# A change to a kernel

A Trainium2 kernel in raw Bass. Each change is traced through the code before it is run; then its result is given, and at the end why.

## The inputs

From the reference program:

~~~python
D_MODEL = 1024
BATCH = 1
SEQ = 256
DEPTH = 1
HEAD_DIM = 64
POOL_WIDTH = D_MODEL // 4
POOL_WINDOWS = (2, 4, 8, 16)
POOL_GROUPS = len(POOL_WINDOWS)
POOL_GROUP_DIM = POOL_WIDTH // POOL_GROUPS
ATTN_WIDTH = D_MODEL - POOL_WIDTH
ATTN_HEADS = ATTN_WIDTH // HEAD_DIM
DILATION_CFG = ((128, 1), (512, 4), (2048, 16))
N_DIL = len(DILATION_CFG)
HEADS_PER_DIL = ATTN_HEADS // N_DIL
ATTN_OUT_WIDTH = HEADS_PER_DIL * HEAD_DIM
IN_PROJ_WIDTH = POOL_WIDTH + 3 * ATTN_WIDTH
OUT_PROJ_WIDTH = POOL_WIDTH + ATTN_OUT_WIDTH
ROT_DIM = HEAD_DIM // 4
ROPE_THETA = 500000.0
D_FF = 11 * D_MODEL // 4
CONV_WIDTH = 3
BLOCK = 128
NORM_EPS = 1e-6
N_MOD = 6
DEPTH_2 = 2
ROPE_THETA_2 = 10000.0
Q_BLOCK = 128
A_HEADS = 8
A_HEAD_DIM = 64
IDX_HEADS = 8
IDX_DIM = 64
DSA_TOPK_MAX = 256
B_HEADS = 8
B_HEAD_DIM = 64
MOBA_BLOCK = 256
MOBA_TOPK = 3
MOBA_Q_CHUNK = 16
EVEN_IN_COLS = int(sum(EVEN_COLS))
EVEN_SPLITS = tuple(int(c) for c in np.cumsum(EVEN_COLS)[:-1])
C_HEADS = 16
def setup_inputs(seed=0):
    out = dict(first_inputs(seed))
    for name, value in second_inputs(seed + 1).items():
        if name != "x":
            out[name + "_2"] = value
    return out
def setup_inputs(seed=0):
    import zlib
    import numpy as np
    out = dict(_drawn_inputs(seed))
    spreads = {}
    factors = {'b_pool': 3.189,
     'conv_b': 4.742,
     'attn_norm_2': 3.709,
     'ffn_norm_2': 8.0,
     'final_norm_2': 2.838,
     'mla_q_norm_2': 8.0,
     'mla_kv_norm_2': 8.0,
     'peer_w_q_2': 3.669,
     'peer_sub_keys_2': 3.68,
     'peer_u_2': 4.106,
     'peer_v_2': 3.675}
    for name, (base, spread) in spreads.items():
        noise = np.random.default_rng([zlib.crc32(name.encode()), seed]).standard_normal(out[name].shape)
        drawn = base * np.exp(spread * noise) if base else spread * noise
        out[name] = __import__('jax').numpy.asarray(drawn.astype(out[name].dtype))
    for name, factor in factors.items():
        out[name] = (out[name] * factor).astype(out[name].dtype)
    return out
~~~

## The kernel

This version passes the check below. Parts that the changes do not touch are left out, as marked.

~~~python
import numpy as np
import concourse.bass as bass
from concourse import mybir
from contextlib import ExitStack
F32 = mybir.dt.float32
U32 = mybir.dt.uint32
I32 = mybir.dt.int32
ALU = mybir.AluOpType
ACT = mybir.ActivationFunctionType
AX = mybir.AxisListType
D = 1024
NEG = -1.0e30
LOW = -3.0e38
EPS = 1e-6
D_FF = 2816
NG = 16
NW = 6
NB = 6
PACE = (296.0, 216.3, 243.3)
C_ID, C_MASK, C_FREQ, C_SGN, C_IOTA, C_END = 0, 128, 1152, 1264, 1376, 1392
PROJ = {
    "win": (D, [(512 * i, 512) for i in range(5)]),
    "hyi": (D, [(0, 512), (512, 128), (640, 512), (1152, 72), (1224, 512), (1736, 512), (2248, 512)]),
    "hyo": (D, [(0, 512), (512, 512)]),
    "mli": (D, [(0, 512), (512, 512), (1024, 32)]),
    "muq": (768, [(512 * i, 512) for i in range(3)]),
    "mkv": (256, [(512 * i, 512) for i in range(4)]),
# ... lines 28 to 33 stand in the diff
def by_vector(l, t, hd, j):
    return j % 2 == 1 and (hd < 4 and not ((l, t) == (0, 0) and hd < 2) or (l, t) == (1, 1))
ROUNDS = [(l, tile, hd) for l in range(2) for tile in range(2) for hd in range(8)]
def order():
    steps = []
    def put(*step):
        steps.append(step)
    def ada():
        for i in range(12):
            put("ada", i, 0)
            yield
            put("ada", i, 1)
            if i not in (0, 4, 8, 10):
                put("total", i - 1)
            if i in (9, 11):
                yield
            if i in (3, 7, 9, 11):
                put("total", i)
                for n in range({3: 0, 7: 6, 9: 8, 11: 10}[i], i + 1):
                    put("finish", n)
            elif i in (5, 6):
                put("finish", i - 1)
            yield
    def projection(name, tiles):
        K, cols = PROJ[name[0]]
        for c in range(len(cols)):
            for k0 in range(0, K // 128, 4):
                for t in tiles:
                    put("mm", name, tiles, c, k0, t)
                    yield 0.85 * min(4, K // 128 - k0)
            for t in tiles:
                put("evac", name, c, t)
    def attention(name, units, cost):
        for u in range(units + 2):
            if u < units:
                put("score", name, u)
            if 1 <= u <= units:
# ... lines 71 to 76 left out
    mods = ada()
    for _ in range(8):
# ... lines 79 to 82 left out
    win = projection(("win",), (0, 1))
    next(win)
    put("mod", "x1")
    put("angles")
    for n, _ in enumerate(win, 1):
# ... lines 88 to 92 left out
    for n, _ in enumerate(attention(("a1",), 8, 1.0)):
# ... lines 94 to 98 left out
    put("wout")
# ... lines 100 to 103 left out
    put("up", 0, 0)
# ... lines 105 to 107 left out
    for ch in range(11):
        put("up", ch, 1)
        if 1 <= ch <= 5:
            next(mods)
        if ch == 5:
            put("gfold")
    put("warm")
    for c in range(2):
        for k in range(22):
            put("down", 0, c, k)
# ... lines 118 to 123 left out
    def down_later():
        for c, ks in ((1, range(8, 22)), (1, range(8)), (0, range(22))):
            for k in ks:
                put("down", 1, c, k)
                yield
    later = down_later()
    for _ in range(14):
        next(later)
    def hybrid(t):
# ... lines 133 to 141 left out
        yield from projection(("hyi", t), (t,))
# ... lines 143 to 148 left out
        yield from projection(("hyo", t), (t,))
    def mla(t):
# ... lines 151 to 158 left out
        yield from projection(("mli", t), (t,))
        put("sq", f"m{t}q")
        put("sq", f"m{t}kv")
        yield 1.0
        put("norm", f"m{t}q")
        put("norm", f"m{t}kv")
        put("lin", t)
        yield from projection(("muq", t), (t,))
        yield from projection(("mkv", t), (t,))
# ... lines 168 to 172 left out
        yield from projection(("mlo", t), (t,))
    def choose(t, l):
# ... lines 175 to 182 left out
        put("keys", t, l)
        def pick(g):
            for part, units in enumerate((3.0, 3.0, 2.5, 2.5, 2.5, 2.5, 0.5)):
                put("pick", t, l, g, part)
                yield units
        picking = iter(())
        for g in range(4):
            for k0 in (0, 4):
                put("mm", ("wq", t, l), (t,), g, k0, t)
                yield 3.4
                for _, units in zip(range(4), picking):
                    yield units
# ... lines 195 to 198 left out
        else:
            left.append(picking)
# ... lines 201 to 203 left out
    for now, past in zip(ROUNDS + [None], [None] + ROUNDS):
        if now == (1, 1, 1):
            waiting = waiting + [("hold",)]
        for j in range(16):
            if now:
                experts.append(waiting + [("u", *now, j)])
                waiting = []
            if past:
                experts.append(waiting + [("v", *past, j)])
# ... lines 213 to 215 left out
    at = [0]
    def upto(n):
        while at[0] < min(n, len(experts)):
            steps.extend(experts[at[0]])
            at[0] += 1
    def together(until, total, *slow):
        first, spent = at[0], 0.0
        for gen in slow:
            for units in gen:
                spent += units or 1.0
# ... lines 226 to 228 left out
    for _ in hy:
        if steps[-1][0] in ("score", "turn", "value"):
            for _ in zip(range(2), later):
# ... lines 232 to 259 left out
def program(nc, a, out):
    ctx = ExitStack()
    with ctx:
        def sb(name, cols, dt=F32):
            return ctx.enter_context(nc.sbuf_tensor(name, [128, cols], dt))
# ... lines 265 to 268 left out
        xs = sb("xs", 2 * D)
        hs = sb("hs", 2 * D)
        hTs = sb("hTs", 8 * 256)
        gains = sb("gains", 3 * D)
        tabs = sb("tabs", 4 * 112)
        small = sb("small", 512)
        wring = sb("wring", NW * 2048)
        gring = sb("gring", NG * D)
# ... lines 277 to 285 left out
        w_landed = [sem(f"w_landed{i}") for i in range(NW + len(HELD))]
# ... lines 287 to 292 left out
        w_read = sem("w_read")
        vec, ada_read, ms_done, h_ready, x_ready, roped, top_ready, angle, gains_free, ones_ready = (
            sem(n) for n in ("vec", "ada_read", "ms_done", "h_ready", "x_ready", "roped", "top_ready", "angle",
                             "gains_free", "ones_ready"))
        gate_in, chosen, dotted, weighted, y_added, row_added = (
            sem(n) for n in ("gate_in", "chosen", "dotted", "weighted", "y_added", "row_added"))
        sq_done, rt_done, exp_done, silu_exp, sin_done, ffn_act, gate_exp, act_done, diag_ready = (
            sem(n) for n in ("sq_done", "rt_done", "exp_done", "silu_exp", "sin_done", "ffn_act", "gate_exp",
                             "act_done", "diag_ready"))
        summed = sem("summed")
        held = sem("held")
        ident = consts[:, C_ID:C_ID + 128]
        def mask(g, t):
            return consts[:, C_MASK + 256 * g + 128 * (1 - t):C_MASK + 256 * g + 256]
        iota = consts[:, C_IOTA:C_IOTA + 16]
        freq = consts[:, C_FREQ:C_FREQ + 112]
        sgn = consts[:, C_SGN:C_SGN + 112]
        x = [xs[:, D * t:D * (t + 1)] for t in range(2)]
        h = [hs[:, D * t:D * (t + 1)] for t in range(2)]
        hT = hTs[:, :].rearrange("p (k s) -> p k s", k=8)
        late = [gains[:, D * i:D * (i + 1)] for i in range(3)]
        norm_cols = small[:, 368:392]
        cc = tabs[:, 0:224].rearrange("p (t c) -> p t c", t=2)
        ss = tabs[:, 224:448].rearrange("p (t c) -> p t c", t=2)
# ... lines 317 to 322 stand in the diff
        gain = late + [gring[:, 13 * D:14 * D]]
        cw = keep[:, 0:128]
        crow = keep[0:8, 128:256]
        cwT = keep[:, 256:344]
        cwT_and_norms = keep[:, 256:368]
        ones = keep[:, 384:512]
        cT8 = small[:, 0:8]
        cact = small[:, 12:20]
        mod = gring[:, 0:6 * D]
        sh_m, sc_m, gt_m, sh_f, sc_f, gt_f = (mod[:, D * i:D * (i + 1)] for i in range(6))
        poolB = gring[:, 6 * D:8 * D].rearrange("p (s g t) -> p s g t", s=2, g=4)
        bp = gring[:, 8 * D:8 * D + 512]
        wp = gring[0:64, 8 * D + 512:8 * D + 768].rearrange("p (g c) -> p g c", g=4)
        accs = [gring[:, 12 * D + 512 * i:12 * D + 512 * i + 512] for i in range(2)]
        proj = keep[:, 1024:6144].rearrange("p (t c) -> p t c", t=2)
        cat = hs[:, 0:1024].rearrange("p (t c) -> p t c", t=2)
        mixT = hs[0:64, 1024:2048].rearrange("p (g t) -> p g t", g=4)
        qkT = work[:, 3072:6144].rearrange("p (b s) -> p b s", b=12)
        angb = work[:, 0:1120].rearrange("p (b t c) -> p b t c", b=5, t=2)
        ybuf = work[:, 3072:5120].rearrange("p (t c) -> p t c", t=2)
        gT = keep[:, 512:512 + 22 * 256].rearrange("p (j s) -> p j s", j=22)
        conv = [work[:, 1024 + 512 * i:1024 + 512 * (i + 1)] for i in range(4)]
        pj = work[:, 3072:5632]
        kT6 = keep[:, 0:1536].rearrange("p (b s) -> p b s", b=6)
# ... lines 347 to 367 left out
        norm_n = {s[1]: n for s, n in counted(("xnorm", "norm")).items() if s[0] == "norm"}
        h_n = {s[1]: n for n, s in enumerate((s for s in steps if s[0] == "mod" or (
            s[0] == "norm" and (s[1][0] in "hcm" or s[1][:3] == "fin"))), 1)}
        x_n = {s[1]: n for s, n in counted(("add",)).items()}
        unit_n = {s[1:]: n for s, n in counted(("score",)).items()}
        chosen_n = {s[1:4]: n for s, n in counted(("pick",)).items() if s[4] == 6}
        chosen_n = {key: n // 7 for key, n in chosen_n.items()}
        gather_n = {s: n - 1 for s, n in counted(("u", "v")).items()}
        gathers = [s for s in steps if s[0] in "uv"]
        dot_n = {s[1:]: n for s, n in counted(("u",)).items()}
        sum_n = {s[1:]: n for n, s in enumerate((s for s in steps if s[0] == "v" and not by_vector(*s[1:])), 1)}
        add_n = {s[1:]: n for n, s in enumerate((s for s in steps if s[0] == "v" and by_vector(*s[1:])), 1)}
        first_sum, last_sum, last_add = set(), set(), {}
        for tile in ((0, 0), (0, 1), (1, 0), (1, 1)):
            sums = [key for key in sum_n if key[0:2] == tile]
            first_sum.add(sums[0])
            last_sum.add(sums[-1])
            last_add[tile] = ([sum_n[sums[-1]]], [n for key, n in add_n.items() if key[0:2] == tile])
        round_n = {r: n for n, r in enumerate(ROUNDS, 1)}
        last_of = [("v", l, t, 7, 15) for l, t in ((0, 0), (0, 1), (1, 0), (1, 1))]
        y_n = {(s[1], s[2]): n for n, s in enumerate(last_of, 1)}
        roped_n = {}
        for s in steps:
            if s[0] == "evac" and (s[1][0], s[2]) == ("win", 3) or s[0] == "mrope" or (
                    s[0] == "evac" and s[1][0] == "hyi" and s[2] < 6):
                roped_n[s] = len(roped_n) + 1
        loads = []
        for s in steps:
            if s[0] == "ada":
                loads.append((s, 1))
            elif s[0] == "mm" and s[5] == s[2][0]:
                loads.append((("mm", s[1], s[3], s[4]), 1))
            elif s[0] == "keys":
                loads.append((s, 1))
# ... lines 402 to 408 stand in the diff
        for n, key in enumerate(HELD):
            w_at[key] = (NW + n, 16)
        ringed = [load for load in loads if load[0] not in HELD]
        for n, (key, parts) in enumerate(ringed):
            tally[n % NW] += 16 * parts
            w_at[key] = (n % NW, tally[n % NW])
            w_before[key] = ringed[n - NW][0] if n >= NW else None
        use = {}
        w_free = {s: (ada_read, 2 * s[1] + s[2] + 1) for s, _ in loads if s[0] == "ada"}
        def norm_small(name):
            m = 2 if name == "x" else 1
            n = 0 if name == "x" else norm_n[name]
            at = 32 + 16 * (n % 8)
            return [small[:, at + m * i:at + m * (i + 1)] for i in range(8)]
        def unit_small(name, u):
            at = 160 + 8 * (unit_n[(name, u)] % 16)
            return small[:, at:at + 8]
        def unit(name, u):
            if name[0] == "a1":
                t, hh = u // 4, u % 4
                segs = []
                for g in range(3):
                    hd = 4 * g + hh
                    r = 64 * (hd % 2)
                    segs.append((qkT[r:r + 64, hd // 2, 128 * t:128 * t + 128], qkT[r:r + 64, 6 + hd // 2, :],
# ... lines 434 to 436 left out
            if name[0] == "ml":
                ob = work[:, 3072:4096]
                return t, [(mqT[:, u, :], mkT[0:96, u, :], lambda kt: mv[:, kt, 64 * u:64 * u + 64],
                            mask(3, t))], float(np.float32(96 ** -0.5)), ob[:, 64 * u:64 * u + 64]
# ... lines 441 to 461 left out
        def tensor_engine(eng):
# ... lines 463 to 476 left out
            def ready(key):
                b, n, _ = use[key]
                pe.wait_ge(emptied[b], n)
            def turn(key, srcs, who=None):
                for i0 in range(0, len(srcs), 4):
                    b, ps = take((*key, i0), who)
                    grp = srcs[i0:i0 + 4]
                    c = grp[0].shape[1]
# ... lines 485 to 491 left out
            def columns():
                pe.wait_ge(l_cols, 80)
                b, ps = take("cols", "vec")
# ... lines 495 to 499 left out
            def hturn(name, *_):
# ... lines 501 to 504 left out
            def lhs_of(name, t):
                cols = slice(128 * t, 128 * t + 128) if name[0] == "win" else slice(0, 128)
                if name[0] == "mkv":
                    return lambda k: hT[:, 6 + k, cols]
                return lambda k: hT[:, k, cols]
            def lhs_ready(name, t):
                key = {"win": ("hT", f"x{t}"), "hyi": ("hT", f"h{t}"), "mli": ("hT", f"m{t}"), "hyo": ("obT", "hy", t),
                       "mlo": ("obT", "ml", t), "muq": ("lin", t), "mkv": ("lin", t)}.get(name[0])
                if name[0] == "wq":
# ... lines 514 to 516 left out
            def mm(name, tiles, c, k0, t):
                K, cols = PROJ[name[0]]
                kt, n = K // 128, cols[c][1]
                nk = min(4, kt - k0)
                if k0 == 0 and t == tiles[0]:
                    for tl in tiles:
                        take(("mm", name, c, tl), "act" if name[0] == "wq" else "vec" if name[0] in (
                            "hyo", "mlo") or name[0] == "hyi" and c < 6 else None)
                b, n_full, _ = use[("mm", name, c, t)]
                ps = PS[:, 512 * b:512 * b + n]
                key = ("mm", name, c, k0)
                s, landed = w_at[key]
                pe.wait_ge(w_landed[s], landed)
                lhs_ready(name, t)
                lhs = lhs_of(name, t)
                for k in range(k0, k0 + nk):
                    ins = pe.e.matmul(ps, lhs(k), slot[s][:, k - k0, 0:n], start=(k == 0), stop=(k == kt - 1))
                if k0 + nk == kt:
# ... lines 535 to 541 left out
            def pool():
                pe.wait_ge(l_pool, 64)
                for t in range(2):
                    ready(("mm", ("win",), 0, t))
# ... lines 546 to 551 left out
                for t in range(2):
                    pe.wait_ge(roped, roped_n[("evac", ("win",), 3, t)])
# ... lines 554 to 562 left out
                for t in range(2):
                    for i0 in (0, 4, 8):
                        ready(("qk", t, i0))
                    for c in (3, 4):
                        ready(("mm", ("win",), c, t))
            def score(name, u):
                t, segs, _, _ = unit(name, u)
                if u == 0 and name[0] == "ml":
# ... lines 571 to 573 left out
                    for c in range(4):
                        ready(("mm", ("mkv", t), c, t))
                nk = 128 * (t + 1)
                for g, (q, k, _, _) in enumerate(segs):
                    b, ps = take(("score", name, u, g), "vec")
                    pe.e.matmul(ps[:, 0:nk], q, k[:, 0:nk], start=True, stop=True).then_inc(full[b], 1)
# ... lines 580 to 583 left out
            def value(name, u):
                t, segs, _, _ = unit(name, u)
# ... lines 586 to 589 left out
                if name[0] == "hy" and u == 0:
                    ready(("mm", ("hyi", t), 6, t))
# ... lines 592 to 601 left out
            def apart(key, lhs, kt, groups, banks):
                for t in range(2):
                    for c in groups:
                        b, ps = take((*key, t, c))
                        for k in range(kt):
                            load = ("wout", c, 0)
                            s, landed = w_at[load]
                            pe.wait_ge(w_landed[s], landed)
                            ins = pe.e.matmul(ps, lhs(k, t), slot[s][:, k % 4, :], start=(k == 0), stop=(k == kt - 1))
                            w_free[load] = (full[b], use[(*key, t, c)][1])
                        ins.then_inc(full[b], 1)
            def wout():
# ... lines 614 to 616 left out
            def down(t, c, k):
                if (t, c, k) == (0, 0, 0):
                    for ch in range(11):
                        ready(("uv", ch))
                if t == 0 and k == 0:
                    take(("dn", c), ("vec", "act")[c])
                load = ("down", c, k - k % 4)
                s, landed = w_at[load]
                pe.wait_ge(w_landed[s], landed)
                first, last = (0, 21) if t == 0 or c == 0 else (8, 7)
                ps = ybank[c] if t else PS[:, 512 * use[("dn", c)][0]:512 * use[("dn", c)][0] + 512]
                ins = pe.e.matmul(ps, gT[:, k, 128 * t:128 * t + 128], slot[s][:, k % 4, :], start=(k == first),
# ... lines 629 to 633 left out
                elif t and load not in HELD and k in (11, 15, 19, 21):
# ... lines 635 to 637 left out
            def up(ch, half):
                if half or ch == 0:
                    if half == 0 or ch:
                        take(("ug", ch), "vec")
                        take(("uv", ch), "vec")
                c0, n = ((0, 128) if half == 0 else (128, 128)) if ch == 0 else (0, 256)
                if ch == 0:
                    for _, i0 in h_groups(f"f{half}"):
                        ready(("hT", f"f{half}", i0))
                for key, off in ((("ug", ch), 0), (("uv", ch), 256)):
                    b, n_full, _ = use[key]
                    for j in range(2):
                        for k in range(8):
                            s, landed = w_at[("up", ch, k // 4)]
                            pe.wait_ge(w_landed[s], landed)
                            ins = pe.e.matmul(PS[:, 512 * b + 256 * j + c0:512 * b + 256 * j + c0 + n],
                                              slot[s][:, k % 4, off + 128 * j:off + 128 * j + 128], hT[:, k, c0:c0 + n],
                                              start=(k == 0), stop=(k == 7))
                    if half or ch:
                        ins.then_inc(full[b], 1)
                        for g in range(2):
                            w_free[("up", ch, g)] = (full[b], n_full)
            def hqk(t):
                taken[2] = 4
                pe.wait_ge(roped, roped_n[("evac", ("hyi", t), 5, t)])
                turn(("hq", t), [pj[:, 128 * i:128 * i + 128] for i in range(12)])
                turn(("hk", t), [pj[:, 1536 + 128 * i:1664 + 128 * i] for i in range(6)])
            def index(t):
                nk = 128 * (t + 1)
# ... lines 667 to 670 left out
                for g in range(8):
                    r = 64 * (g % 2)
                    b, ps = take(("index", t, g), "act")
                    pe.e.matmul(ps[:, 0:nk], hqT[r:r + 64, 4 + g // 2, :], kT6[r:r + 64, 1, 0:nk], start=True,
# ... lines 675 to 680 left out
            def linturn(t):
                pe.wait_ge(h_ready, h_n[f"m{t}kv"])
# ... lines 683 to 687 left out
            def keys(t, l):
                s, landed = w_at[("keys", t, l)]
                pe.wait_ge(w_landed[s], landed)
                kv = wring[:, 2048 * s:2048 * s + 2048].rearrange("p (b c) -> p b c", b=16)
                turn(("ky", t, l), [kv[:, i, :] for i in range(16)], "act")
                w_free[("keys", t, l)] = (full[use[("ky", t, l, 12)][0]], use[("ky", t, l, 12)][1])
            def qturn(t, l, g):
                ready(("mm", ("wq", t, l), g, t))
# ... lines 696 to 718 left out
            does = {"start": start, "columns": columns, "total": total, "mod": hturn, "hT": hturn, "mm": mm, "pool": pool, "score": score,
                    "turn": attturn, "value": value, "cat": catturn, "wout": wout, "up": up, "down": down, "hqk": hqk,
                    "index": index, "obT": obT, "lin": linturn, "mqk": mqk, "keys": keys, "qturn": qturn, "v": expert}
# ... lines 722 to 724 left out
        def emptying(lane, me, copy):
            def arrived(key):
                b, n, _ = use[key]
# ... lines 728 to 732 left out
            def there(key):
                b, n, _ = use[key]
                lane.wait_ge(emptied[b], n)
            def turned(key, n, dst, before=None):
                for i0 in range(0, n, 4):
                    if use[(*key, i0)][2] == me:
# ... lines 739 to 743 left out
                        freed((*key, i0), copy(d, ps[0:d.shape[0], 0:128 * m].rearrange("p (b q) -> p b q", q=128)))
            def hturn(name, *_):
# ... lines 746 to 748 left out
                cols = slice(128 * t, 128 * t + 128) if name[0] in "xf" else slice(0, 128)
                turned(("hT", name), 8, lambda i0, n: hT[:, i0:i0 + n, cols])
            def evac(name, c, t):
                key = ("mm", name, c, t)
                if use[key][2] != me or name[0] in ("hyo", "mlo") or name[0] == "hyi" and c < 6:
                    return
                c0, n = PROJ[name[0]][1][c]
                ps = arrived(key)[:, 0:n]
                if name[0] == "mkv":
# ... lines 758 to 762 left out
                if name[0] == "hyi":
                    freed(key, copy(valv[:, 0:4, t, :], ps.rearrange("p (b w) -> p b w", w=128)))
                    return
                dst = {"win": lambda: proj[:, t, c0:c0 + n], "mli": lambda: lin[:, c0:c0 + n],
                       "muq": lambda: qf[:, c0:c0 + n]}[name[0]]()
# ... lines 768 to 803 left out
        def norm_of(name):
            t = int(name[3] if name[:3] == "fin" else name[1])
            if name[0] in "yg":
                return t, ybuf[:, t, :], D, None, None, h[t]
            if name[0] == "f" and name[:3] != "fin":
                return t, x[t], D, None, None, h[t]
            if name[2:] == "q":
                return t, lin[:, 0:768], 768, None, lin[:, 0:768], h[t][:, 0:768]
            if name[2:] == "kv":
                return t, lin[:, 768:1024], 256, None, lin[:, 768:1024], h[t][:, 768:1024]
            return t, x[t], D, {"c": lambda: late[int(name[2])], "f": lambda: late[2]}.get(
                name[0], lambda: None)(), h[t], h[t]
        def scalar_engine(eng):
            ac = Lane(eng)
            def copy(dst, src):
                return ac.e.activation(dst, src, ACT.Copy)
# ... lines 820 to 831 left out
            def rows_ready(name):
# ... lines 833 to 847 left out
                elif name[0] == "c":
                    for c in range(2):
                        there(("mm", (("hyo", "mlo")[int(name[2])], t), c, t))
                elif name[2:]:
                    for c in range(2):
                        there(("mm", ("mli", t), c, t))
                else:
                    ac.wait_ge(y_added, y_n[(0, t)])
            def norm(name):
                t, src, n, _, _, junk = norm_of(name)
# ... lines 858 to 863 left out
                else:
                    ac.e.activation(junk, src, ACT.Square, accum_out=c[0]).then_inc(sq_done, 1)
# ... lines 866 to 875 left out
            def score(name, u):
                t, segs, scale, _ = unit(name, u)
# ... lines 878 to 881 left out
            def up(ch, half):
                if half:
                    there(("ug", ch))
                    ac.e.activation(conv[ch % 4], conv[ch % 4], ACT.Gelu_apprx_tanh).then_inc(ffn_act, 1)
            def index(t):
                nk = 128 * (t + 1)
                for g in range(8):
                    q = work[:, 3584 + 256 * (g % 2):3584 + 256 * (g % 2) + nk]
# ... lines 890 to 892 left out
                    freed(("index", t, g), ac.e.activation(q, ps[:, 0:nk], ACT.Relu))
            def keys(t, l):
                turned(("ky", t, l), 16, lambda i0, n: kyT[:, i0:i0 + n, :])
            def qturn(t, l, g):
                key = ("mm", ("wq", t, l), g, t)
# ... lines 898 to 905 left out
            def gate(l, t, hd):
                c0 = 128 * t + 16 * hd
                ac.wait_ge(dotted, 16 * round_n[(l, t, hd)])
                ac.e.activation(acts[:, c0:c0 + 16], acts[:, c0:c0 + 16], ACT.Gelu).then_inc(act_done, 1)
# ... lines 910 to 925 left out
            own = {"start": start, "xnorm": xnorm, "sq": norm, "angles": angles, "warm": warm, "score": score, "up": up,
                   "index": index, "keys": keys, "qturn": qturn, "pick": pick, "gate": gate, "v": expert}
# ... lines 928 to 933 left out
        def vector_engine(eng):
# ... lines 935 to 957 left out
            def columns():
                ps = arrived("cols")
                done(e.tensor_copy(cwT, ps[:, 0:88]))
                freed("cols", e.tensor_copy(norm_cols, ps[:, 88:112]))
            def by_gain(key, at):
                for i0 in (0, 4):
                    ps = arrived((*key, i0))
                    freed((*key, i0), e.tensor_tensor(
                        hT[:, i0:i0 + 4, 0:128], ps.rearrange("p (b q) -> p b q", q=128),
                        norm_cols[:, at + i0:at + i0 + 4].unsqueeze(2).to_broadcast([128, 4, 128]), ALU.mult))
# ... lines 968 to 972 left out
            def ada(i, g):
                ac = accs[i % 2]
                s, landed = w_at[("ada", i, g)]
                ve.wait_ge(w_landed[s], landed)
# ... lines 977 to 980 left out
                for k in range(4 * g, 4 * g + 4):
                    if k == 0:
                        ins = e.tensor_scalar(ac, slot[s][:, 0, :], cact[:, 0:1], None, ALU.mult)
                    else:
                        ins = e.scalar_tensor_tensor(ac, slot[s][:, k % 4, :], cact[:, k:k + 1], ac, ALU.mult, ALU.add)
# ... lines 986 to 1002 left out
            def xnorm():
                c = norm_small("x")
                ve.wait_ge(sq_done, 2)
                e.tensor_scalar(c[1], c[0], 1.0 / D, EPS, ALU.mult, ALU.add).then_inc(ms_done, 1)
# ... lines 1007 to 1025 left out
            def norm(name):
                t, src, n, g, dst, _ = norm_of(name)
# ... lines 1028 to 1036 left out
                if g is not None:
                    ve.wait_ge(l_gains2, 48)
                    e.scalar_tensor_tensor(dst, src, c[7], g, ALU.mult, ALU.mult).then_inc(h_ready, 1)
                elif dst is not None:
                    e.tensor_scalar(dst, src, c[7], None, ALU.mult).then_inc(h_ready, 1)
            def add(name):
                t = int(name[1])
                gt = gt_m if name[0] == "y" else gt_f
                if name == "g1":
                    for c in range(2):
                        cols = slice(512 * c, 512 * c + 512)
                        ins = done(e.scalar_tensor_tensor(h[1][:, cols], ybank[c], norm_small(name)[7], gt[:, cols],
# ... lines 1049 to 1055 left out
            def angles():
# ... lines 1057 to 1061 left out
                P2 = 2.0 * np.pi
                C1 = 6.28125
                C2 = float(np.float32(np.round((P2 - C1) * 2 ** 22) / 2 ** 22))
                C3 = float(np.float32(P2 - C1 - C2))
                MG = 12582912.0
                PI = float(np.nextafter(np.float32(np.pi), np.float32(0)))
                ang, n1, r1, r2 = (angb[:, i, :, :] for i in range(4))
                for n, (shift, back) in enumerate(((0.0, 0.0), (0.25, float(np.float32(np.pi / 2)))), 1):
# ... lines 1070 to 1080 left out
            def rope(dst, src, t, which, heads, b1, b2):
# ... lines 1082 to 1088 left out
                done(e.tensor_tensor(va, src, c, ALU.mult))
                done(e.tensor_tensor(vb[:, :, 0:hw], src[:, :, hw:w], s0, ALU.mult))
                return (e.tensor_tensor(vb[:, :, hw:w], src[:, :, 0:hw], s1, ALU.mult),
                        lambda: e.tensor_tensor(dst, va, vb, ALU.add))
            TR16, TR64, TR32 = (0, 16), (16, 64), (80, 32)
            def evac(name, c, t):
                key = ("mm", name, c, t)
                if name[0] == "win" and c == 3:
                    for i in range(4):
                        there(("mm", name, i, t))
                    src = proj[:, t, 256:1792].rearrange("p (h w) -> p h w", w=64)[:, :, 0:16]
                    o = 1024 * t
                    last, total = rope(src, src, t, TR16, 24, work[:, o:o + 384], work[:, o + 512:o + 896])
# ... lines 1102 to 1104 left out
                elif name[0] in ("hyo", "mlo"):
# ... lines 1106 to 1108 left out
                elif name[0] == "hyi" and c < 6:
                    c0 = PROJ["hyi"][1][c][0]
                    at, w = SPOTS[c0]
# ... lines 1112 to 1114 left out
                    dst = pj[:, at:at + w]
                    last, total = rope(dst.rearrange("p (h w) -> p h w", w=64),
                                       ps[:, 0:w].rearrange("p (h w) -> p h w", w=64), t, TR64, w // 64, r1, r2)
                    if c0 == 512:
                        done(last)
                        read = freed(key, e.tensor_copy(val(t, 8), ps[:, 64:128]))
                    elif c0 == 1152:
# ... lines 1122 to 1127 left out
                    if w == 64:
                        ve.wait_ge(*done(total()))
                        e.tensor_copy(pj[:, at + 64:at + 128], dst).then_inc(roped, 1)
# ... lines 1131 to 1136 left out
                    ve.wait_ge(*freed(("py", t), e.tensor_tensor(cat[:, t, 0:256], ps[:, 0:256], bp[:, 0:256], ALU.add)))
                    done(e.tensor_tensor(cat[:, t, 0:256], cat[:, t, 0:256], bp[:, 256:512], ALU.mult))
            def score(name, u):
                t, segs, scale, _ = unit(name, u)
                nk = 128 * (t + 1)
                buf, back = unit_bufs(name, u)[0:2]
                s = unit_small(name, u)
                if name[0] == "hy" and u < 8:
                    sc = work[:, 3072:3072 + nk]
# ... lines 1146 to 1149 left out
                if name[0] == "hy" and u == 8:
                    sc = work[:, 3072:3072 + nk]
                    sel = work[:, 3328:3328 + nk]
# ... lines 1153 to 1158 left out
                for g, (_, _, _, m) in enumerate(segs):
                    ps = arrived(("score", name, u, g))
                    last = freed(("score", name, u, g), e.tensor_tensor_reduce(
                        buf[:, nk * g:nk * g + nk], ps[:, 0:nk], m[:, 0:nk], 1.0, LOW, ALU.add, ALU.max, s[:, g:g + 1]))
# ... lines 1163 to 1172 left out
            def value(name, u):
                t, _, _, dst = unit(name, u)
# ... lines 1175 to 1185 left out
            def up(ch, half):
                if not half:
                    return
                acc_ = conv[ch % 4]
                gate_ps = arrived(("ug", ch))
                for j in range(2):
                    jj = 2 * ch + j
# ... lines 1193 to 1200 left out
                    if j:
                        freed(("ug", ch), ins)
                    else:
                        done(ins)
                ps = arrived(("uv", ch))
                ve.wait_ge(ffn_act, ch + 1)
                freed(("uv", ch), e.tensor_tensor(gT[:, 2 * ch:2 * ch + 2, :],
# ... lines 1208 to 1215 left out
            def index(t):
                nk = 128 * (t + 1)
                sc = work[:, 3072:3072 + nk]
                for g in range(8):
                    q = work[:, 3584 + 256 * (g % 2):3584 + 256 * (g % 2) + nk]
# ... lines 1221 to 1227 left out
                wsc = float(np.float32(8 ** -0.5 * 64 ** -0.5))
                done(e.scalar_tensor_tensor(sc, sc, wsc, mask(3, t), ALU.mult, ALU.add))
            def mrope_key(t):
                there(("mm", ("mli", t), 2, t))
                kr = lin[:, 1024:1056].unsqueeze(1)
                ve.wait_ge(h_ready, h_n[f"m{t}kv"])
# ... lines 1234 to 1237 left out
            def mrope(t):
                for c in range(3):
                    there(("mm", ("muq", t), c, t))
                for c in range(4):
                    there(("mm", ("mkv", t), c, t))
# ... lines 1243 to 1336 left out
            def hold():
                ve.wait_ge(h_ready, h_n["c11"])
                for b in range(2, 6):
                    ve.wait_ge(emptied[b], max(n for bank, n, _ in use.values() if bank == b))
# ... lines 1341 to 1349 left out
            def gate(l, t, hd):
                c0 = 128 * t + 16 * hd
                ve.wait_ge(act_done, round_n[(l, t, hd)])
                ve.wait_ge(chosen, chosen_n[(t, l, hd // 2)])
                e.tensor_tensor(acts[:, c0:c0 + 16], acts[:, c0:c0 + 16], sel_g[:, c0:c0 + 16],
# ... lines 1355 to 1360 left out
                    ve.wait_ge(row_landed[i % NG], 16 * (i // NG + 1))
                    if n > 1:
                        ve.wait_ge(row_added, n - 1)
                    in_x = (l, t) != (1, 1)
                    e.scalar_tensor_tensor(x[t] if in_x or (hd, j) == (7, 15) else vbank, row[i % NG], acts[:, c:c + 1],
                                           x[t] if in_x or (hd, j) == (0, 1) else vbank, ALU.mult,
                                           ALU.add).then_inc(row_added, 1)
                if (hd, j) == (7, 15):
                    sums, adds = last_add[(l, t)]
                    ve.wait_ge(row_added, adds[-1])
                    ve.wait_ge(summed, sums[-1])
                    for n in range(2):
                        xn = x[t][:, 512 * n:512 * n + 512]
                        ins = e.tensor_tensor(xn, ybank[n], xn, ALU.add)
                    ins.then_inc(y_added, 1)
            own = {"start": start, "ada": ada, "finish": finish, "xnorm": xnorm, "xscale": xscale, "norm": norm, "add": add,
                   "angles": angles, "score": score, "value": value, "fold": fold, "up": up, "gfold": gfold,
                   "index": index, "mrope": mrope, "hold": hold, "u": dot, "gate": gate, "v": expert, "pick": pick}
            first = {"mod": modulate, "turn": attturn, "lin": mrope_key}
            own.update({"columns": columns, "hTe": hturn_gain, "lin": linturn})
            after = {"evac": evac, "pool": pool}
            for s in steps:
                for part in (first, does, own, after):
                    if s[0] in part:
# ... lines 1385 to 1397 stand in the diff
            def start():
                group(l_first, (crow, a["c"].rearrange("o (r c) -> (o r) c", c=128)), (ident, a["consts"][:, 0:128]))
                group(l_cols, (cw[0:66, :], a["conv_w"][0].rearrange("t (j c) -> (t j) c", c=128)),
                      (cw[66:88, :], a["conv_b"].rearrange("o (j c) -> (o j) c", c=128)),
                      (cw[88:104, :], a["attn_norm_2"].rearrange("o (j c) -> (o j) c", c=128)),
# ... lines 1403 to 1409 stand in the diff
                          (gain[0], a["g_pre_mix"][0].partition_broadcast(128)))
                if (i, g) == (4, 1):
                    group(l_bias1, (mod[:, 2048:4096], a["b_ada"][0, 2048:4096].partition_broadcast(128)))
                if (i, g) == (8, 1):
                    group(l_gains, (mod[:, 4096:6144], a["b_ada"][0, 4096:6144].partition_broadcast(128)),
                          *((gain[n], a[w][0].partition_broadcast(128)) for n, w in
                            ((1, "g_post_mix"), (2, "g_pre_ffn"), (3, "g_post_ffn"))))
            def xscale():
                group(l_tabs, (consts[:, 128:C_END], a["consts"][:, 128:C_END]), (ipos[:, :], a["pos"]))
            def poolload():
                group(l_pool, (gring[:, 6 * D:8 * D], a["pool_band"]),
                      (bp[:, 0:256], a["b_pool"][0].rearrange("g c -> (g c)").partition_broadcast(128)),
                      (bp[:, 256:512], a["pool_scale"][0].partition_broadcast(128)),
                      (wp, a["w_pool"][0].rearrange("g c d -> c g d")))
# ... lines 1424 to 1442 stand in the diff
                      (late[2], a["final_norm_2"].partition_broadcast(128)))
            def down(t, c, k):
# ... lines 1445 to 1456 stand in the diff
                    sp.wait_ge(h_ready, h_n[name])
                    sp.e.dma_start(out[0, 128 * t:128 * t + 128, :], h[t]).then_inc(stored, 16)
            warms = [0]
            def warm():
                warms[0] += 1
                if warms[0] == 2:
                    gains2()
            does = {"start": start, "ada": ada, "xscale": xscale, "poolload": poolload, "mm": mm, "wout": wout, "up": up,
                    "warm": warm, "down": down, "keys": keys, "norm": norm}
            for s in steps:
                if s[0] in does:
                    does[s[0]](*s[1:])
            sp.wait_ge(stored, 32)
        def gpsimd_engine(eng):
            gp = Lane(eng)
            def gather(kind, table, l, t, hd, j):
                i = gather_n[(kind, l, t, hd, j)]
                c = 128 * t + 16 * hd + j
                if i >= NG:
                    before = gathers[i - NG]
                    if before[0] == "u":
                        gp.wait_ge(dotted, dot_n[before[1:]])
                    elif by_vector(*before[1:]):
# ... lines 1480 to 1501 left out
def shape_constants():
    c = np.zeros((128, C_END), np.float32)
    c[:, C_ID:C_ID + 128] = np.eye(128, dtype=np.float32)
    t = (128 * np.arange(2)[None, :, None] + np.arange(128)[:, None, None])
    s = np.arange(256)[None, None, :]
    d = t - s
    m = np.zeros((128, 4, 2, 256), np.float32)
    for g, ok in enumerate(((d >= 0) & (d <= 128), (d >= 0) & (d % 4 == 0), (d >= 0) & (d % 16 == 0), d >= 0)):
        m[:, g] = np.where(ok, 0.0, NEG)
    c[:, C_MASK:C_MASK + 1024] = m[:, :, 1].reshape(128, 1024)
    f8 = np.float32(500000.0) ** (-np.arange(0, 16, 2, dtype=np.float32) / np.float32(16))
    f32_ = np.float32(1) / (np.float32(10000.0) ** (np.arange(0, 64, 2, dtype=np.float32) / np.float32(64)))
    f16 = np.float32(1) / (np.float32(10000.0) ** (np.arange(0, 32, 2, dtype=np.float32) / np.float32(32)))
    c[:, C_FREQ:C_FREQ + 112] = np.concatenate([f8, f8, f32_, f32_, f16, f16])
    c[:, C_SGN:C_SGN + 112] = np.concatenate([v * np.ones(n) for n in (8, 32, 16) for v in (-1, 1)])
    c[:, C_IOTA:C_IOTA + 16] = np.arange(16)
    tt, sx = np.arange(256)[None, :], np.arange(256)[:, None]
    band = np.zeros((256, 4, 256), np.float32)
    for g, w in enumerate((2, 4, 8, 16)):
        inside = (sx <= tt) & (sx > tt - w)
        band[:, g] = inside / np.minimum(tt + 1, w) - (sx == tt)
    band = band.reshape(2, 128, 4, 256).transpose(1, 0, 2, 3).reshape(128, 2048)
    return {"consts": c, "pool_band": np.ascontiguousarray(band)}
_INS = ["x", "c", "positions", "w_ada", "b_ada", "g_pre_mix", "g_post_mix", "g_pre_ffn", "g_post_ffn", "w_in",
        "w_pool", "b_pool", "pool_scale", "w_out", "w_up", "conv_w", "conv_b", "w_down", "positions_2",
        "attn_norm_2", "ffn_norm_2", "final_norm_2", "hyb_w_in_2", "hyb_w_out_2", "mla_w_in_2", "mla_q_norm_2",
        "mla_kv_norm_2", "mla_w_uq_2", "mla_w_ukv_2", "mla_w_out_2", "peer_w_q_2", "peer_sub_keys_2", "peer_u_2",
        "peer_v_2"]
def kernel(**inputs):
    import concourse.bacc as _bacc
    from concourse import mybir as _mybir
    from concourse.bass_utils import run_bass_kernel_spmd as _run
# ... lines 1534 to 1539 stand in the diff
        v = np.ascontiguousarray(value)
        arrays[f"in_{name}_dram"] = v
        args[name] = nc.dram_tensor(f"in_{name}_dram", v.shape, _mybir.dt.from_np(v.dtype),
                                    kind="ExternalInput").ap()
    out = nc.dram_tensor("out_0_dram", (1, 256, 1024), _mybir.dt.float32, kind="ExternalOutput").ap()
    program(nc, args, out)
    r = _run(nc, [arrays], core_ids=[0])
    return r.results[0]["out_0_dram"]
~~~

## The check

Each version is built for the chip and then run in the instruction-level simulator with its race detector on. The run must end, and the outputs must be finite and agree with the reference within bounds. A version can fail by a data race, a semaphore race, a deadlock, NaN or inf, wrong values, a read of memory that it has not written, or a refusal by the build. The simulator fills memory that was never written with NaN and refuses most reads of bytes that still belong to an earlier tile. The race detector takes semaphore waits and drains, with what follows from them, as order. Queue order serves between TensorE's matmuls and transposes, except in the row-tile case below; on another engine it does not order a compute instruction's write after an earlier compute instruction's read, whatever the distance. It also counts as data races, when nothing orders them, two engines on one PSUM bank and 32-partition quadrant, reads included; two matmuls from different row tiles of one tiling mode into one bank and quadrant; and two Pool instructions in which different Q7 cores both read or both write the same 16 partitions, the cores being counted from each operand's start partition. A wait on an engine's compute instruction covers its earlier compute instructions. Most reads of SBUF or PSUM bytes last written under another tensor's name are refused, padding included.

## Change 1, to the kernel above

~~~diff
--- before.py
+++ after.py
@@ -28,6 +28,36 @@
     "mlo": (D, [(0, 512), (512, 512)]),
     "wq": (D, [(512 * i, 512) for i in range(4)]),
 }
+SOURCE = {"win": "w_in", "hyi": "hyb_w_in_2", "hyo": "hyb_w_out_2", "mli": "mla_w_in_2", "muq": "mla_w_uq_2",
+          "mkv": "mla_w_ukv_2", "mlo": "mla_w_out_2", "wq": "peer_w_q_2"}
+def unit_parts():
+    units = {"w_ada": [(("ada", i, g), 512 * g, 4, ((512 * i, 512),)) for i in range(12) for g in range(2)],
+             "w_out": [(("wout", c, 0), 0, 4, ((512 * c, 512),)) for c in range(2)],
+             "w_up": [(("up", ch, g), 512 * g, 4, ((256 * ch, 256), (D_FF + 256 * ch, 256)))
+                      for ch in range(11) for g in range(2)],
+             "w_down": [(("down", c, k), 128 * k, min(4, 22 - k), ((512 * c, 512),))
+                        for c in range(2) for k in range(0, 22, 4)]}
+    for short, w in SOURCE.items():
+        K, cols = PROJ[short]
+        units[w] = [((short, c, k0), 128 * k0, min(4, K // 128 - k0), (cols[c],))
+                    for c in range(len(cols)) for k0 in range(0, K // 128, 4)]
+    return units
+def unit_places():
+    places = {}
+    for w, units in unit_parts().items():
+        at = 0
+        for key, _, nk, parts in units:
+            n = sum(n for _, n in parts)
+            places[key] = (w, at, nk, n)
+            at += 128 * nk * n
+    return places
+def unit_rows(w, name):
+    flat = []
+    for _, r0, nk, parts in unit_parts()[name]:
+        cols = np.concatenate([w[:, r0:r0 + 128 * nk, c0:c0 + n] for c0, n in parts], 2)
+        cols = cols.reshape(w.shape[0], nk, 128, -1).transpose(0, 2, 1, 3)
+        flat.append(cols.reshape(w.shape[0], -1))
+    return np.concatenate(flat, 1)
 HELD = {("down", 0, 0): 0, ("down", 0, 4): 2, ("down", 0, 8): 6, ("down", 0, 12): 8, ("down", 0, 16): 10,
         ("down", 0, 20): 4, ("down", 1, 0): 12, ("down", 1, 4): 14}
 SPOTS = {0: (0, 512), 512: (1536, 64), 640: (512, 512), 1152: (1664, 64), 1224: (1024, 512), 1736: (1792, 512)}
@@ -317,6 +347,8 @@
         hbank, vbank = PS[:, 1024:2048], PS[:, 2048:3072]
         ybank = [PS[:, 512 * i:512 * (i + 1)] for i in (6, 7)]
         slot = [wring[:, 2048 * i:2048 * (i + 1)].rearrange("p (k n) -> p k n", n=512) for i in range(NW)]
+        flat = [wring[:, 2048 * i:2048 * (i + 1)] for i in range(NW)]
+        flat += [gring[:, D * i:D * i + (1024 if key[2] == 20 else 2048)] for key, i in HELD.items()]
         slot += [gring[:, D * i:D * i + (1024 if key[2] == 20 else 2048)].rearrange("p (k n) -> p k n", n=512)
                  for key, i in HELD.items()]
         row = [gring[:, D * i:D * (i + 1)] for i in range(NG)]
@@ -402,7 +434,7 @@
             elif s[0] == "wout":
                 loads += [(("wout", c, 0), 1) for c in range(2)]
             elif s[0] == "up" and (s[1], s[2]) != (0, 1):
-                loads += [(("up", s[1], g), 2) for g in range(2)]
+                loads += [(("up", s[1], g), 1) for g in range(2)]
             elif s[0] == "down" and s[1] == 0 and s[3] % 4 == 0:
                 loads.append((("down", s[2], s[3]), 1))
         w_at, w_before, tally = {}, {}, [0] * NW
@@ -1385,13 +1417,18 @@
                         part[s[0]](*s[1:])
         def sync_engine(eng):
             sp = Lane(eng)
-            def weights(key, parts):
+            places = unit_places()
+            def weights(key, unit, l=0):
                 s, _ = w_at[key]
                 if w_before.get(key):
                     sp.wait_ge(*w_free[w_before[key]])
-                for col, w, r0, nk, c0, n in parts:
-                    src = w[r0:r0 + 128 * nk, c0:c0 + n].rearrange("(k p) n -> p k n", p=128)
-                    sp.e.dma_start(slot[s][:, 0:nk, col:col + n], src).then_inc(w_landed[s], 16)
+                w, at, nk, n = places[unit]
+                src = a[w][l, at:at + 128 * nk * n].rearrange("(p c) -> p c", p=128)
+                if n == 512:
+                    sp.e.dma_start(flat[s][:, 0:nk * n], src).then_inc(w_landed[s], 16)
+                else:
+                    sp.e.dma_start(slot[s][:, 0:nk, 0:n],
+                                   src.rearrange("p (k n) -> p k n", n=n)).then_inc(w_landed[s], 16)
             def group(landed, *pairs):
                 for dst, src in pairs:
                     sp.e.dma_start(dst, src).then_inc(landed, 16)
@@ -1403,7 +1440,7 @@
                       (cw[104:110, :], a["mla_q_norm_2"].rearrange("o (j c) -> (o j) c", c=128)),
                       (cw[110:112, :], a["mla_kv_norm_2"].rearrange("o (j c) -> (o j) c", c=128)))
             def ada(i, g):
-                weights(("ada", i, g), [(0, a["w_ada"][0], 512 * g, 4, 512 * i, 512)])
+                weights(("ada", i, g), ("ada", i, g))
                 if (i, g) == (3, 1):
                     group(l_x, (x[0], a["x"][0, 0:128, :]), (x[1], a["x"][0, 128:256, :]))
                     group(l_bias0, (mod[:, 0:2048], a["b_ada"][0, 0:2048].partition_broadcast(128)),
@@ -1424,19 +1461,15 @@
             def mm(name, tiles, c, k0, t):
                 if t != tiles[0]:
                     return
-                K, cols = PROJ[name[0]]
-                w = {"win": "w_in", "hyi": "hyb_w_in_2", "hyo": "hyb_w_out_2", "mli": "mla_w_in_2",
-                     "muq": "mla_w_uq_2", "mkv": "mla_w_ukv_2", "mlo": "mla_w_out_2", "wq": "peer_w_q_2"}[name[0]]
                 l = name[2] if name[0] == "wq" else 0
-                weights(("mm", name, c, k0), [(0, a[w][l], 128 * k0, min(4, K // 128 - k0), *cols[c])])
+                weights(("mm", name, c, k0), (name[0], c, k0), l)
             def wout():
                 for c in range(2):
-                    weights(("wout", c, 0), [(0, a["w_out"][0], 0, 4, 512 * c, 512)])
+                    weights(("wout", c, 0), ("wout", c, 0))
             def up(ch, half):
                 if (ch, half) != (0, 1):
                     for g in range(2):
-                        weights(("up", ch, g), [(0, a["w_up"][0], 512 * g, 4, 256 * ch, 256),
-                                                (256, a["w_up"][0], 512 * g, 4, D_FF + 256 * ch, 256)])
+                        weights(("up", ch, g), ("up", ch, g))
             def gains2():
                 sp.wait_ge(gains_free, 1)
                 group(l_gains2, *((late[l], a["ffn_norm_2"][l].partition_broadcast(128)) for l in range(2)),
@@ -1445,12 +1478,12 @@
                 if t == 0 and k % 4 == 0:
                     if ("down", c, k) in HELD:
                         sp.wait_ge(gains_free, 1)
-                    weights(("down", c, k), [(0, a["w_down"][0], 128 * k, min(4, 22 - k), 512 * c, 512)])
+                    weights(("down", c, k), ("down", c, k))
             def keys(t, l):
                 s, _ = w_at[("keys", t, l)]
                 sp.wait_ge(*w_free[w_before[("keys", t, l)]])
                 kv = wring[:, 2048 * s:2048 * s + 2048].rearrange("p (b c) -> p b c", b=16)
-                sp.e.dma_start(kv, a["peer_sub_keys_2"][l].rearrange("h t n c -> n (h t) c")).then_inc(w_landed[s], 16)
+                sp.e.dma_start(kv, a["peer_sub_keys_2"][l]).then_inc(w_landed[s], 16)
             def norm(name):
                 if name[:3] == "fin":
                     t = int(name[3])
@@ -1534,6 +1567,10 @@
     nc = _bacc.Bacc("TRN2", target_bir_lowering=False, num_devices=1, dynamic_dma_scratch_size=8192)
     arrays, args = {}, {}
     given = {n: inputs[n] for n in _INS if n[:9] != "positions"}
+    for w in unit_parts():
+        given[w] = unit_rows(given[w], w)
+    keys = given["peer_sub_keys_2"]
+    given["peer_sub_keys_2"] = keys.transpose(0, 3, 1, 2, 4).reshape(keys.shape[0], 128, 16, 128)
     given["pos"] = np.concatenate([np.asarray(inputs[n]).reshape(2, 128).T for n in ("positions", "positions_2")], 1)
     given.update(shape_constants())
     for name, value in given.items():
~~~

### Trace

1. Hunks in order.
 - Module level: adds `SOURCE`, `unit_parts`, `unit_places` and `unit_rows`, which are host-side tables and a packer.
 - `program`: adds `flat`, 2-D views of the `wring` slots and of the held `gring` regions.
 - `loads`: each `up` entry drops from 2 parts to 1, which changes the `tally` of `w_landed[s]`.
 - `sync_engine.weights`: one DMA per unit, from a packed 1-D range of DRAM into `flat[s]` or `slot[s]`.
 - Callers `ada`, `mm`, `wout`, `up` and `down` pass unit keys.
 - `keys`: the source becomes `a["peer_sub_keys_2"][l]`.
 - `kernel`: packs fourteen-odd tensors before the DRAM tensors are made.

2. Packed layout. `unit_rows` takes `w[:, r0:r0+128*nk, c0:c0+n]`, joins parts on axis 2, then does `reshape(L, nk, 128, -1).transpose(0, 2, 1, 3)`. Element (p, k, n) is therefore row `r0+128*k+p`, column n. The removed load used `"(k p) n -> p k n"` with p=128, which is the same row for (p, k). The flat order is p, then k, then n. The device reads `"(p c) -> p c"` with p=128, so c = nk*n and column `k*n_total + n`. The two agree, element for element.

3. Offsets. Do `unit_places` and the concatenation walk the same order? Both iterate `unit_parts()[w]`, and `at += 128 * nk * n` equals the size of one flattened block per layer.
 - First trip, `w_ada`: ("ada",0,0) at 0, ("ada",0,1) at 128*4*512 = 262144.
 - Middle, hyi: c=0 takes two blocks of 262144, so c=1 starts at 524288 with n=128 and block size 65536; c=2 starts at 655360.
 - Last, `w_down` c=1, k=20: nk = min(4, 2) = 2. Each c holds 22*128*512 = 1441792 elements, so it starts at 1441792 + 20*128*512 = 2752512 and ends at 2883584 = 2816*1024. That is exactly the tensor.

4. Do the unit keys match what callers pass?
 - `ada` passes `("ada", i, g)`, i 0..11, g 0..1.
 - `mm` passes `(name[0], c, k0)`, and the units use `(short, c, k0)` with k0 stepping by 4 up to K//128: muq gives 0 and 4 (nk 4 and 2), mkv gives 0 (nk 2). `order()` issues k0 in `range(0, K // 128, 4)`, and `choose` issues wq with (0, 4).
 - `wout` passes `("wout", c, 0)`.
 - `up` passes `("up", ch, g)`, ch 0..10.
 - `down` passes `("down", c, k)` only for `k % 4 == 0`.
 - `unit` and `key` are separate arguments; `w_at` is still addressed with `("mm", name, c, k0)`. Every name resolves.

5. Destination widths.
 - `n == 512` writes `flat[s][:, 0:nk*512]`. A ring slot is 2048 wide; nk = 4 fills it and nk = 2 fills 1024. In that case `slot[s][:, k, 0:512]` is `flat` column `512*k`, so the PE reads land on the written bytes.
 - Held: `("down", 0, 20)` has a 1024 view and nk*n = 1024. Held indices are `NW + n` in `HELD` order; `flat` and `slot` both append in that order.
 - The narrow units (n of 128, 72, 32) go through `slot[s][:, 0:nk, 0:n]` with the source split to p k n, both [128, nk, n]. The readers use `slot[s][:, k - k0, 0:n]`, with n from `cols[c][1]`: equal.

6. `up` columns. Previously gate columns went to slot columns 0:256 and value columns (from `D_FF + 256 * ch`) to 256:512. Now the two parts are concatenated on axis 2 in that order, giving n = 512. The PE reads `off + 128 * j` with off 0 for `ug` and 256 for `uv`. For ch=10 the value part runs 2816+2560 = 5376 to 5632, the end of w_up. The order holds.

7. Semaphore count for `up`. Could the PE still wait for 32? `tally[n % NW] += 16 * parts` now adds 16 per load, and the single DMA does `.then_inc(w_landed[s], 16)`. `w_at` carries the running tally, and `pe.wait_ge(w_landed[s], landed)` takes it from there. The printed ada, mm, apart, down, up and keys waits all read `w_at`. No literal 32 on this semaphore is printed. Slot assignment is by load index n, not by parts, so `w_before` does not move. A wait set too high would hang; there is none.

8. Semaphore race on `w_landed[s]`. The Trainium skill warns that two DMAs in flight on one semaphore can meet a wait early. Here a second load of a slot passes `sp.wait_ge(*w_free[w_before[key]])`, and for `up` that is `full[b]` raised by the last matmul of the half that finishes the chunk, itself after the PE's wait on the landed count. So one DMA per semaphore is in flight, fewer than before, when an `up` load had two. Held slots have semaphores `NW + n`, each used once with 16.

9. WAR on slots. The free points (`ada_read`, `full`, `w_read`) are unchanged and belong to the readers. The written span per unit equals the earlier span: the same slot columns of the same tensor `wring` or `gring`, so neither the name check nor the extent differs. The held writes keep `sp.wait_ge(gains_free, 1)` before them in `down`.

10. `keys`. The old source was `"h t n c -> n (h t) c"`. The host does `transpose(0, 3, 1, 2, 4)`, giving (L, n, h, t, c), then reshape to (L, 128, 16, 128), so index b = (h t). The destination `kv` is `"p (b c) -> p b c"`, b=16, c=128. The shapes and order match. The semaphore stays at 16, with parts 1.

11. Legality of the DMAs. `a[w][l, at:...]` on a (L, total) tensor is a 1-D run; splitting it gives 128 rows of 8192 bytes for a full unit. `pool_band` already moves 128 rows of 2048 floats into `gring` on the same queue. The descriptor count per engine is tiny against the 65,535 limit. All changed DMAs are SBUF and DRAM, with fp32 on both sides so no cast, and dim 0 alone steps partitions.

12. Host side and other readers of the packed tensors. `given` holds every name in `unit_parts()`: w_ada, w_out, w_up, w_down plus the eight `SOURCE` values, all in `_INS`. Indexing and `np.concatenate` give 2-D arrays, and `np.ascontiguousarray(value)` follows. `kernel`'s local `keys` does not collide with the engine's function. Printed code reads those tensors only through `weights`. Lines 1480 to 1501 are left out; the printed part of `gather` takes a `table` argument and nothing printed there names a weight matrix. The wq layer index, previously `a[w][l]`, is kept by `l = name[2]`.

13. Coverage. win spans 5*512 = 2560 columns; w_out has 512 rows = 4 blocks. Every column block that was loaded is packed.

14. Weighing. No fault was found. The riskiest new access is the single `up` DMA into `flat[s]`, with its landed count halved. It is closed by `loads += [(("up", s[1], g), 1) for g in range(2)]` together with the one `.then_inc(w_landed[s], 16)`. What remains is the left-out code, which might name `flat` or a weight tensor. The forecast is a pass.

Verdict before the run: it passes the check (chance of passing: 94 in 100).

### Result

The version passed the check. It also gave the right result on a Trainium2 chip.

## Why change 1 passed

A near version deadlocked:

~~~text
DeadlockException: Deadlock detected!
simulate(): machine quiescent with 59 timeline(s) still parked — deadlock:
  core 0 I-10336: parked on SemWait { wait: SyncWait { sync_type: semaphore, id: 126, ant_name: Some("late_down"), wait_mode: sem_ge_imm, wait_value: Some(1), wait_reg: None }, receive_overhead_ns: 8 }
  core 0 I-14528: parked on SemWait { wait: SyncWait { sync_type: semaphore, id: 101, ant_name: Some("full1"), wait_mode: sem_ge_imm, wait_value: Some(16), wait_reg: None }, receive_overhead_ns: 0 }
[cut]
~~~

From that version to this one:

~~~diff
--- before.py
+++ after.py
@@ -435,5 +435,5 @@
                 loads += [(("wout", c, 0), 1) for c in range(2)]
             elif s[0] == "up" and (s[1], s[2]) != (0, 1):
-                loads += [(("up", s[1], g), 2) for g in range(2)]
+                loads += [(("up", s[1], g), 1) for g in range(2)]
             elif s[0] == "down" and s[1] == 0 and s[3] % 4 == 0:
                 loads.append((("down", s[2], s[3]), 1))
~~~

The place most likely to break is the landed count of the `up` loads. Earlier, each `up` unit issued two DMAs on `w_landed[s]`, 32 in all. The new `weights` issues one, `.then_inc(w_landed[s], 16)`, so `loads += [(("up", s[1], g), 1) for g in range(2)]` must add 16 through `tally[n % NW] += 16 * parts`. It does, and the PE's `pe.wait_ge(w_landed[s], landed)` in `up` can be met.

The near version differs only in keeping 2 there. Its tally for a slot's first `up` load is 16 above what arrives. The PE therefore stops in `up`, and the slot's next load cannot fill the gap, since SP waits first on `w_free[w_before[key]]`, which the stopped matmuls would signal. The message shows waits on "late_down" and "full1", not on `w_landed`, and is cut. Likely both are downstream of the parked PE, which raises `full` on its matmuls.

The rule comes from the code: the planned tally must equal the increments issued. The data agree too: `unit_rows` packs p, k, n and `"(p c) -> p c"` reads it so. The pass on the chip was reported with the result.

The trace in hindsight. Step 7 decided it: one increment of 16 against a tally of 16 per `up` load, and it noted that too high a wait would hang, which the near version showed. Step 1 is false in "packs fourteen-odd tensors": `unit_parts` holds 4 + 8 = 12, and `peer_sub_keys_2` makes 13. Steps 2 to 6 and 10 recount correctly, the last `w_down` block ending at 2883584 included. Step 12 left lines 1480 to 1501 open and step 14 the left-out code in general; the pass settles both for the simulator, and the chip's right result for that run.

To carry over. When several DMAs on one semaphore are merged into one, check that the table from which the waits are computed counts the increments now issued, and that packed source order matches the slot's reading order.
